# Last expert's final column part: combine through one fp32 matmul from a shared row buffer, with the output written in five parts

A Trainium2 kernel in raw Bass, reviewed for correctness before it was run.

## The reference

~~~python
import jax, jax.numpy as jnp
from jax import lax
import numpy as np
D_MODEL = 1024
BATCH = 1
SEQ = 256
DEPTH = 2
CONV_WIDTH = 512
CONV_HEADS = 8
CONV_HEAD_DIM = CONV_WIDTH // CONV_HEADS
CONV_K = 3
GMLP_WIDTH = 512
GMLP_HEADS = 4
GMLP_HEAD_DIM = GMLP_WIDTH // GMLP_HEADS
CHUNK = 128
MIX_WIDTH = CONV_WIDTH + GMLP_WIDTH
IN_PROJ_WIDTH = 3 * CONV_WIDTH + 2 * GMLP_WIDTH
D_FF_DENSE = 2816
N_EXPERTS = 8
TOP_K = 2
D_FF_EXPERT = 3584
N_DENSE = (DEPTH + 1) // 2
N_MOE = DEPTH // 2
ALPHA = (2 * DEPTH) ** 0.25
BETA = (8 * DEPTH) ** -0.25
LN_EPS = 1e-5
RMS_EPS = 1e-6
kernel_name = "hybrid_conv_sgu_moe_deepnorm"
def layer_norm(x, g, b):
    xf = x.astype(jnp.float32)
    mu = jnp.mean(xf, axis=-1, keepdims=True)
    var = jnp.mean(jnp.square(xf - mu), axis=-1, keepdims=True)
    return ((xf - mu) * lax.rsqrt(var + LN_EPS)).astype(x.dtype) * g + b
def head_rms_norm(y, n_heads, head_dim):
    bsz, s, _ = y.shape
    yf = y.astype(jnp.float32).reshape(bsz, s, n_heads, head_dim)
    yf = yf * lax.rsqrt(jnp.mean(jnp.square(yf), axis=-1, keepdims=True) + RMS_EPS)
    return yf.reshape(bsz, s, n_heads * head_dim).astype(y.dtype)
def causal_short_conv(h, w):
    hp = jnp.pad(h, ((0, 0), (CONV_K - 1, 0), (0, 0)))
    return w[0] * hp[:, :-2] + w[1] * hp[:, 1:-1] + w[2] * hp[:, 2:]
def chunked_spatial_gating(u, v, v_g, v_b, w_s, b_s):
    bsz, s, _ = v.shape
    v = layer_norm(v, v_g, v_b)
    v = v.reshape(bsz, s // CHUNK, CHUNK, GMLP_HEADS, GMLP_HEAD_DIM)
    causal = jnp.tril(jnp.ones((CHUNK, CHUNK), dtype=bool))
    w_causal = jnp.where(causal, w_s, jnp.zeros_like(w_s))
    z = jnp.einsum("hts,bnshd->bnthd", w_causal, v) + b_s.T[None, None, :, :, None]
    return u * z.reshape(bsz, s, GMLP_WIDTH)
def hybrid_mixer(x, w_in, conv_w, v_g, v_b, w_s, b_s, out_g, w_out):
    proj = x @ w_in
    b_gate, c_gate, h, u, v = jnp.split(
        proj, [CONV_WIDTH, 2 * CONV_WIDTH, 3 * CONV_WIDTH, 3 * CONV_WIDTH + GMLP_WIDTH], axis=-1)
    y_conv = b_gate * causal_short_conv(c_gate * h, conv_w)
    y_sg = chunked_spatial_gating(jax.nn.gelu(u, approximate=False), jax.nn.gelu(v, approximate=False),
                                  v_g, v_b, w_s, b_s)
    y = jnp.concatenate([head_rms_norm(y_conv, CONV_HEADS, CONV_HEAD_DIM),
                         head_rms_norm(y_sg, GMLP_HEADS, GMLP_HEAD_DIM)], axis=-1) * out_g
    return y @ w_out
def swiglu(x, wg, wu, wd):
    return (jax.nn.silu(x @ wg) * (x @ wu)) @ wd
def moe_swiglu(x, w_router, we_gate, we_up, we_down):
    logits = (x @ w_router).astype(jnp.float32)
    top_vals, top_idx = lax.top_k(logits, TOP_K)
    gates = jax.nn.softmax(top_vals, axis=-1)
    combine = jnp.einsum("bske,bsk->bse", jax.nn.one_hot(top_idx, N_EXPERTS, dtype=jnp.float32), gates)
    combine = combine.astype(x.dtype)
    out = jnp.zeros_like(x)
    for e in range(N_EXPERTS):
        out = out + combine[..., e:e + 1] * swiglu(x, we_gate[e], we_up[e], we_down[e])
    return out
def setup_inputs(seed: int = 0) -> dict:
    key = jax.random.key(seed)
    ks = jax.random.split(key, 24)
    n = jax.random.normal
    f32 = jnp.float32
    return {
        "x": n(ks[0], (BATCH, SEQ, D_MODEL), f32),
        "w_in": n(ks[1], (DEPTH, D_MODEL, IN_PROJ_WIDTH), f32) * D_MODEL ** -0.5,
        "conv_w": n(ks[2], (DEPTH, CONV_K, CONV_WIDTH), f32) * CONV_K ** -0.5,
        "v_g": 1.0 + 0.01 * n(ks[3], (DEPTH, GMLP_WIDTH), f32),
        "v_b": 0.01 * n(ks[4], (DEPTH, GMLP_WIDTH), f32),
        "w_s": n(ks[5], (DEPTH, GMLP_HEADS, CHUNK, CHUNK), f32) * CHUNK ** -0.5,
        "b_s": 1.0 + 0.01 * n(ks[6], (DEPTH, GMLP_HEADS, CHUNK), f32),
        "out_g": 1.0 + 0.01 * n(ks[7], (DEPTH, MIX_WIDTH), f32),
        "w_out": n(ks[8], (DEPTH, MIX_WIDTH, D_MODEL), f32) * (BETA * MIX_WIDTH ** -0.5),
        "ln1_g": 1.0 + 0.01 * n(ks[9], (DEPTH, D_MODEL), f32),
        "ln1_b": 0.01 * n(ks[10], (DEPTH, D_MODEL), f32),
        "ln2_g": 1.0 + 0.01 * n(ks[11], (DEPTH, D_MODEL), f32),
        "ln2_b": 0.01 * n(ks[12], (DEPTH, D_MODEL), f32),
        "w_gate": n(ks[13], (N_DENSE, D_MODEL, D_FF_DENSE), f32) * D_MODEL ** -0.5,
        "w_up": n(ks[14], (N_DENSE, D_MODEL, D_FF_DENSE), f32) * D_MODEL ** -0.5,
        "w_down": n(ks[15], (N_DENSE, D_FF_DENSE, D_MODEL), f32) * (BETA * D_FF_DENSE ** -0.5),
        "w_router": n(ks[16], (N_MOE, D_MODEL, N_EXPERTS), f32) * D_MODEL ** -0.5,
        "we_gate": n(ks[17], (N_MOE, N_EXPERTS, D_MODEL, D_FF_EXPERT), f32) * D_MODEL ** -0.5,
        "we_up": n(ks[18], (N_MOE, N_EXPERTS, D_MODEL, D_FF_EXPERT), f32) * D_MODEL ** -0.5,
        "we_down": n(ks[19], (N_MOE, N_EXPERTS, D_FF_EXPERT, D_MODEL), f32) * (BETA * D_FF_EXPERT ** -0.5),
    }
def reference(x, w_in, conv_w, v_g, v_b, w_s, b_s, out_g, w_out, ln1_g, ln1_b, ln2_g, ln2_b,
              w_gate, w_up, w_down, w_router, we_gate, we_up, we_down):
    for i in range(DEPTH):
        mix = hybrid_mixer(x, w_in[i], conv_w[i], v_g[i], v_b[i], w_s[i], b_s[i], out_g[i], w_out[i])
        x = layer_norm(ALPHA * x + mix, ln1_g[i], ln1_b[i])
        if i % 2 == 0:
            ffn = swiglu(x, w_gate[i // 2], w_up[i // 2], w_down[i // 2])
        else:
            ffn = moe_swiglu(x, w_router[i // 2], we_gate[i // 2], we_up[i // 2], we_down[i // 2])
        x = layer_norm(ALPHA * x + ffn, ln2_g[i], ln2_b[i])
    return x
_drawn_inputs = setup_inputs
def setup_inputs(seed=0):
    import zlib
    import numpy as np
    out = dict(_drawn_inputs(seed))
    spreads = {}
    factors = {'v_g': 8.0,
     'v_b': 8.0,
     'b_s': 8.0,
     'out_g': 8.0,
     'ln1_g': 3.076,
     'ln1_b': 2.963,
     'ln2_g': 3.458,
     'ln2_b': 3.134}
    for name, (base, spread) in spreads.items():
        noise = np.random.default_rng([zlib.crc32(name.encode()), seed]).standard_normal(out[name].shape)
        drawn = base * np.exp(spread * noise) if base else spread * noise
        out[name] = __import__('jax').numpy.asarray(drawn.astype(out[name].dtype))
    for name, factor in factors.items():
        out[name] = (out[name] * factor).astype(out[name].dtype)
    return out
~~~

## The kernel before

This version passed the check below.

Parts that the change does not touch are left out, as marked.

~~~python
import concourse.bass as bass
from concourse import mybir
from contextlib import ExitStack
P = 128
BANK = 512
DEPTH = 2
ALPHA = (2 * DEPTH) ** 0.25
LN_EPS = 1e-5
RMS_EPS = 1e-6
TINY = 2.0 ** -126
TOP_K = 2
def hybrid_trunk_kernel(nc, x_in, w_in, conv_w, v_g, v_b, w_s, b_s, out_g, w_out, ln1_g, ln1_b, ln2_g, ln2_b,
                        w_gate, w_up, w_down, w_router, we_gate, we_up, we_down, out):
    f32 = mybir.dt.float32
    f32r = mybir.dt.float32r
    i32 = mybir.dt.int32
    ALU = mybir.AluOpType
    ACT = mybir.ActivationFunctionType
    X = mybir.AxisListType.X
    ds = bass.ds
    _, TOK, D = x_in.shape
    NT = TOK // P
    KD = D // P
    CW = conv_w.shape[2]
    TAPS = conv_w.shape[1]
    CB = CW // P
    GW = v_g.shape[1]
    HEADS = w_s.shape[1]
    E = we_gate.shape[1]
    FF_D = w_gate.shape[2]
    FF_E = we_gate.shape[3]
    CONV_HD = 64
    PIECE = 2048
    RING = 6
    PARTS = 4
    HALF = 2 * P
    COL = 512
    MIX = 2 * 5 + 4
    GROUPS = FF_D // HALF
    STEPS = FF_E // COL
    N_STEPS = E * STEPS
    E_PIECES = 6 * STEPS
    MOE_PIECES = 6 * N_STEPS
    DENSE_AT = MIX
    MIX1_AT = DENSE_AT + 3 * GROUPS
    MOE_AT = MIX1_AT + MIX
    assert FF_D % HALF == 0 and FF_E % COL == 0 and STEPS > 5
    FIRST = ((0, 0, 2), (0, 2, 4), (0, 4, 6), (0, 6, 8), (1, 0, 4), (1, 4, 8))
# ... lines 49 to 59 left out
    with ctx:
        def sb(name, shape, dt=f32):
            return ctx.enter_context(nc.sbuf_tensor(name, shape, dt))
        def sem(name):
            return ctx.enter_context(nc.semaphore(name))
# ... lines 65 to 79 left out
        N_CHAN = DEPTH * (TAPS * CB + KD) + KD
# ... lines 81 to 91 left out
        with ExitStack() as mixers:
            def early(name, shape):
                return mixers.enter_context(nc.sbuf_tensor(name, shape, f32))
# ... lines 95 to 105 left out
        slot_rows = nc.dram_tensor("slot_rows", [(E - 1) * P, D], f32, kind="Internal").ap()
        token_rows = nc.dram_tensor("token_rows", [TOK, D], f32, kind="Internal").ap()
# ... lines 108 to 172 left out
        O_G = DEPTH * TAPS * CB
        O_B = O_G + DEPTH * KD
# ... lines 175 to 179 left out
        accp = ctx.enter_context(nc.psum_tensor("accp", [P, 4, BANK], f32))
        turn = ctx.enter_context(nc.psum_tensor("turn", [P, 4, BANK], f32))
# ... lines 182 to 227 left out
        slots_written, slots_read = sem("slots_written"), sem("slots_read")
        e_silu, e_h, e_hT, e_hT_hi, e_hT_lo, ys_kept, ys_written, scattered, acc_added = (
            sem(n) for n in ("e_silu", "e_h", "e_hT", "e_hT_hi", "e_hT_lo", "ys_kept", "ys_written", "scattered",
                             "acc_added"))
        rows_chosen, rows_loaded = sem("rows_chosen"), [sem(f"rows_loaded{k}") for k in range(TOP_K)]
        over_loaded, over_hi, over_split, over_used, over_pick, over_gathered, over_xg = (
            sem(n) for n in ("over_loaded", "over_hi", "over_split", "over_used", "over_pick", "over_gathered",
                             "over_xg"))
        over_silu, over_h, over_hT, over_hT_hi, over_hT_lo, over_ys_hi, over_ys, over_scattered, over_added = (
            sem(n) for n in ("over_silu", "over_h", "over_hT", "over_hT_hi", "over_hT_lo", "over_ys_hi", "over_ys",
                             "over_scattered", "over_added"))
        half_summed, last_ys_hi, last_ys = sem("half_summed"), sem("last_ys_hi"), sem("last_ys")
        row_mean, row_squares, out_scaled, out_ready = (
            sem(n) for n in ("row_mean", "row_squares", "out_scaled", "out_ready"))
        over_sums = sem("over_sums")
        out_written, dve_step = sem("out_written"), sem("dve_step")
        def upto(p):
            return p + 1
        def split_of(p):
            return (first_split, (4, 6)[p]) if p < 2 else (split_done, p - 1)
        def fills(p):
            doubled = p >= DENSE_AT and p % RING in (DENSE_AT % RING, (DENSE_AT + 1) % RING)
            return p // RING + (1 if p % RING > 1 else 0) + (1 if doubled else 0)
        def transposed(build, n, half=1):
            return 2 * (NT * build + n) + half + 1
        def added(j):
            return NT + j
        ROWS = [(n, k) for n in range(NT) for k in range(TOP_K)]
        ALL_ROWS = len(ROWS)
        def over_piece(e, j):
            return e * E_PIECES + (j + 1)
        def half_of(e, b):
            return 2 * (e - 2) + b
        def tokens_at(e, s):
            return (e + 1, s - 3) if s in (3, 4) and 0 < e < E - 1 else None
        LAST = [slice(0, BANK), slice(BANK, BANK + HALF), slice(BANK + HALF, D)]
        OUT_PARTS = [(n, slice(half * BANK, (half + 1) * BANK)) for n in range(NT) for half in range(2)]
        def last_bank(n, cols):
            return turn[:, 2 * n + (cols.start == BANK), :cols.stop - cols.start]
        def last_sum(cols):
            half, at = divmod(cols.start, BANK)
            return accp[:, half, at:at + cols.stop - cols.start]
        SCATTER = [(n, half) for n in range(NT) for half in range(2)]
        block = ctx.enter_context(nc.Block())
        @block.sync
        def _(sp):
            def load(p, src):
                if p >= RING:
                    sp.wait_ge(*split_of(p - RING))
                dst = raw[:, p % RING, :].rearrange("p (k f) -> p k f", k=src.shape[1])
                sp.dma_start(dst, src).then_inc(slot_filled[p % RING], 16)
            def half_rows(w, half, c0, width):
                return w[half * BANK:(half + 1) * BANK, c0:c0 + width].rearrange("(k p) f -> p k f", p=P)
            def columns(w, c0):
                return w[:, c0:c0 + HALF].rearrange("(k p) f -> p k f", p=P)
            def rows(w, r0):
                return w[r0:r0 + HALF, :].rearrange("(j p) d -> p j d", p=P)
            def mixer(at, l, between):
                for i, c0 in enumerate((3 * CW + GW, CW, 2 * CW, 0, 3 * CW)):
                    for half in range(2):
                        if i:
                            load(at + 2 * i + half, columns(w_in[l], c0 + half * HALF))
                        elif l:
                            load(at + half, half_rows(w_in[l], half, c0, GW))
                    between(i)
                for i in range(4):
                    load(at + 10 + i, rows(w_out[l], i * HALF))
            def small_inputs(i):
                if i == 2:
                    sp.dma_start(ws_raw, w_s.rearrange("l h t s -> t (l h) s")).then_inc(ws_loaded, 16)
                if i == 1:
                    for j, a in enumerate((v_g, v_b)):
                        sp.dma_start(v_rows[:, j, :], a[0].partition_broadcast(P)).then_inc(vrows_loaded, 16)
                if i == 3:
                    sp.dma_start(bs_rows[:], b_s.partition_broadcast(P)).then_inc(bs_loaded, 16)
                if i == 4:
                    for j, a in enumerate((ln1_g, ln1_b)):
                        sp.dma_start(ln_rows[:, j, :], a[0].partition_broadcast(P)).then_inc(ln_loaded, 16)
                    sp.dma_start(wr[:], w_router[0].rearrange("(k p) e -> p k e", p=P)).then_inc(wr_loaded, 16)
            def load_x(n):
                for half in range(2):
                    cols = slice(half * BANK, (half + 1) * BANK)
                    sp.dma_start(x[:, n, cols], x_in[0, n * P:(n + 1) * P, cols]).then_inc(x_loaded[n][half], 16)
            def load_first(p):
                src = columns(w_in[0], 3 * CW + GW + p * HALF)
                dst = raw[:, p, :].rearrange("p (k f) -> p k f", k=KD)
                for c, (piece, k0, k1) in enumerate(FIRST):
                    if piece == p:
                        sp.dma_start(dst[:, k0:k1, :], src[:, k0:k1, :]).then_inc(first_filled[c], 16)
# ... lines 317 to 321 left out
            for half in range(2):
                p = DENSE_AT + half
                sp.wait_ge(*split_of(p - RING))
                dst = raw[:, p % RING, :].rearrange("p (k i f) -> p k i f", k=KD // 2, i=2)
                for i, w in enumerate((w_gate, w_up)):
                    sp.dma_start(dst[:, :, i, :], half_rows(w[0], half, 0, HALF)).then_inc(slot_filled[p % RING], 16)
            for j in range(1, GROUPS):
# ... lines 329 to 347 left out
            for i, (n, cols) in enumerate(OUT_PARTS):
                sp.wait_ge(out_ready, i + 1)
                sp.dma_start(out[0, n * P:(n + 1) * P, cols], x[:, n, cols]).then_inc(out_written, 16)
            sp.wait_ge(out_written, 16 * len(OUT_PARTS))
        @block.gpsimd
        def _(pool):
# ... lines 354 to 362 left out
            def router_constants():
# ... lines 364 to 369 left out
                nc.gpsimd.iota(margin[:], pattern=[[-1, E], [1, E]], base=0, channel_multiplier=0,
                               allow_small_or_imprecise_dtypes=True).then_inc(before_ones, 1)
                pool.wait_ge(before_ones, 1)
                nc.gpsimd.affine_select(out=before_whole, in_=before_whole, compare_op=ALU.is_gt, fill=0.0, base=0,
# ... lines 374 to 402 left out
            def write_rows(e):
                pool.wait_ge(ys_kept, e + 1)
                pool.dma_start(slot_rows[e * P:(e + 1) * P, :], ys_rows[:]).then_inc(ys_written, 16)
            def fetch_tokens(e):
                pool.wait_ge(tokens_known, e // 2)
# ... lines 408 to 423 left out
            for j, (n, k) in enumerate(ROWS):
                if n:
                    pool.wait_ge(acc_added, added(j - TOP_K + 1))
                nc.gpsimd.indirect_dma_start((ys_rows, more_rows)[k][:], None, slot_rows, bass.IndirectOffsetOnAxis(
                    ap=rows_of[:, j:j + 1], axis=0)).then_inc(rows_loaded[k], 16)
# ... lines 429 to 431 left out
        def _(act):
# ... lines 433 to 439 left out
            def split_hi(p):
                act.wait_ge(slot_filled[p % RING], 16 * fills(p))
                if p >= PARTS:
                    act.wait_ge(piece_used, upto(p - PARTS))
                nc.scalar.copy(w_hi[:, p % PARTS, :], raw[:, p % RING, :]).then_inc(hi_done, 1)
            def splits(first, last):
                for p in range(first, last + 1):
# ... lines 447 to 449 left out
            def round_xT(build, n, half, source):
                nc.scalar.copy(xT_hi[:, 4 * half:4 * half + 4, n * P:(n + 1) * P], source).then_inc(xT_hi_ready, 1)
            def round_half(build, n, half):
                act.wait_ge(x_transposed, transposed(build, n, half))
# ... lines 454 to 457 left out
            def first_part(c):
                p, k0, k1 = FIRST[c]
                act.wait_ge(first_filled[c], 16)
                part = slice(k0 * HALF, k1 * HALF)
                nc.scalar.copy(w_hi[:, p, part], raw[:, p, part]).then_inc(first_hi, 1)
            def row_variance(number, n, to=squared):
                i = NT * number + n + 1
# ... lines 465 to 480 left out
            for l in range(DEPTH):
# ... lines 482 to 489 left out
                for i in range(2):
                    used(at + 2 + i)
                    nc.scalar.copy(cg[:, 2 * i:2 * i + 2, :],
                                   turn[:, 2 * i:2 * i + 2, HALF:BANK]).then_inc(cg_copied, 1)
                    split_hi(at + 6 + i)
                for i in range(2):
                    used(at + 4 + i)
                    nc.scalar.copy(q[:, 2 * i:2 * i + 2, 2:],
                                   turn[:, 2 * i:2 * i + 2, HALF:BANK]).then_inc(q_copied, 1)
                    split_hi(at + 8 + i)
                used(at + 6)
                nc.scalar.copy(y[:, 0:2, :], turn[:, 0:2, HALF:BANK]).then_inc(y_conv_copied, 1)
                split_hi(at + 10)
                for i in range(2):
# ... lines 504 to 521 left out
                def round_y(group, i):
                    act.wait_ge(y_normed, 4 * l + 2 * group + i + 1)
                    c = CB * group + 2 * i
                    nc.scalar.copy(y_hi[:, c:c + 2, :], y[:, c:c + 2, :]).then_inc(y_hi_ready, 1)
                if l == 0:
                    act.wait_ge(consts_ready, 1)
# ... lines 528 to 547 left out
                if l == 0:
# ... lines 549 to 555 left out
                    for j in range(GROUPS):
                        p = DENSE_AT + 3 * j + 3
                        if j == 0:
# ... lines 559 to 561 left out
                            act.wait_ge(h_turned, 1)
                            nc.scalar.copy(h_hi[:, 0], accp[:, 2, :].rearrange("p (b t) -> p b t", b=2)).then_inc(
                                h_hi_ready, 1)
                            split_hi(p + 2)
                            continue
                        used(dense_gate(j))
                        nc.scalar.copy(gate_rest, turn[:, 0:2, HALF:BANK]).then_inc(gate_copied, 1)
                        split_hi(p)
                        act.wait_ge(gate_summed, j)
                        nc.scalar.activation(silu_buf[:, j % 2], silu_buf[:, j % 2], ACT.Silu).then_inc(silu_ready, 1)
                        if j < GROUPS - 1:
                            used(dense_up(j))
                            nc.scalar.copy(up_rest, turn[:, 2:4, HALF:BANK]).then_inc(up_copied, 1)
                            split_hi(p + 1)
                        act.wait_ge(h_whole, j + 1)
                        nc.scalar.copy(h_hi[:, j % 2], h_buf[:, j % 2]).then_inc(h_hi_ready, 1)
                        split_hi(p + 2 if j < GROUPS - 1 else p + 1)
                    row_variance(1, 0)
# ... lines 580 to 585 left out
            for n in range(NT):
# ... lines 587 to 593 left out
                act.wait_ge(ln_norm, transposed(2, n, 1))
                nc.scalar.copy(x_hi[:, n, :], x[:, n, :]).then_inc(x_hi_ready, 1)
            split_hi(MOE_AT + 3)
            nc.scalar.preload_act_table(ACT.Exp)
            for b in range(4):
                act.wait_ge(gathered, b + 1)
                nc.scalar.copy(first_hi_tokens[:, 2 * b:2 * b + 2], pairs_hi[:, 2 * b:2 * b + 2]).then_inc(xg_hi_ready, 1)
            act.wait_ge(gap_ready, 1)
            nc.scalar.activation(exp_gap, gap, ACT.Exp).then_inc(gap_exp, 1)
# ... lines 603 to 606 left out
            def round_h(i):
                act.wait_ge(e_hT, i + 1)
                nc.scalar.copy(hT_hi[:], accp[:, 2, :]).then_inc(e_hT_hi, 1)
            def round_last_h():
                act.wait_ge(e_hT, N_STEPS)
                for half in range(2):
                    if half:
                        used(step_down(N_STEPS - 2) + 1)
                        act.wait_ge(e_hT_lo, N_STEPS)
                    cols = slice(half * HALF, (half + 1) * HALF)
                    nc.scalar.copy(hT_hi[:, cols], accp[:, 2, cols]).then_inc(e_hT_hi, 1)
            def keep_ys(e):
                used(step_down(STEPS * (e + 1) - 1) + 1)
                if e:
                    act.wait_ge(ys_written, 16 * e)
                nc.scalar.copy(ys_rows[:], y_sum).then_inc(ys_kept, 1)
            def copy_pick():
                act.wait_ge(slots_written, 1)
                nc.scalar.copy(pickT[:, 1, :], accp[:, 3, TOK:2 * TOK]).then_inc(slots_read, 1)
            def round_tokens(e, half):
                act.wait_ge(xg_turned, half_of(e, half) + 1)
                nc.scalar.copy(xg_hi[e % 2][:, 4 * half:4 * half + 4, :], misc_tokens).then_inc(xg_rounded, 1)
            def scale_tokens(n):
                act.wait_ge(x_lo_ready, NT + 1)
                act.wait_ge(tokens_written, 16 * NT)
                nc.scalar.activation(x[:, n, :], x[:, n, :], ACT.Copy, scale=ALPHA).then_inc(acc_added, 1)
            def after_up(i):
                e, s = divmod(i, STEPS)
                at = tokens_at(e, s)
                if at is not None:
                    round_tokens(*at)
                if e == 0 and s in (2, 3):
                    scale_tokens(s - 2)
                if s == 5 and e == E - 2:
                    copy_pick()
            def after_down(i):
                e, s = divmod(i, STEPS)
                if s == 0 and e:
                    keep_ys(e - 1)
            for i in range(N_STEPS):
                b = step_at(i)
                if i:
                    splits(b + 1, b + 2)
                    after_down(i - 1)
                    splits(b + 3, b + 4)
                silu_step(i)
                if i:
                    round_h(i - 1)
                    splits(b + 5, b + 6)
                else:
                    split_hi(b + 4)
                after_up(i)
            split_hi(MOE_AT + MOE_PIECES - 1)
            round_last_h()
            def finish_rounding():
                for c, cols in enumerate(LAST):
                    act.wait_ge(half_summed, c + 1)
                    nc.scalar.copy(ys_hi[:, cols], last_sum(cols)).then_inc(last_ys_hi, 1)
            def finish_variances():
                act.wait_ge(*split_of(MOE_AT + MOE_PIECES - 1))
                for n in range(NT):
                    row_variance(3, n, raw[:, 0, 0:D])
            def overflow(e):
                def load(j, src):
                    if j >= 2:
                        act.wait_ge(over_split, over_piece(e, j - 2))
                    act.dma_start(raw[:, j % 2, :].rearrange("p (k f) -> p k f", k=src.shape[1]),
                                  src).then_inc(over_loaded, 16)
                def round_piece(j):
                    act.wait_ge(over_loaded, e * (16 * E_PIECES) + 16 * (j + 1))
                    if j >= PARTS:
                        act.wait_ge(over_used, over_piece(e, j - PARTS))
                    nc.scalar.copy(w_hi[:, j % PARTS, :], raw[:, j % 2, :]).then_inc(over_hi, 1)
                wg, wu, wd = (w[0, ds(e, 1)].rearrange("o (k p) f -> p (o k) f", p=P) for w in (we_gate, we_up, we_down))
                act.wait_ge(over_gathered, e + 1)
                nc.scalar.copy(xg_hi[0], slots_hi).then_inc(over_xg, 1)
                nc.scalar.copy(xg_lo[0], slots_lo).then_inc(over_xg, 1)
                nc.scalar.copy(pickT[:, 0, :], accp[:, 3, 0:TOK]).then_inc(over_xg, 1)
                for s in range(STEPS):
                    for i, w in enumerate((wg, wu)):
                        for half in range(2):
                            load(6 * s + 2 * i + half,
                                 w[:, half * KD // 2:(half + 1) * KD // 2, s * COL:(s + 1) * COL])
                            round_piece(6 * s + 2 * i + half)
                    act.wait_ge(over_used, over_piece(e, 6 * s + 1))
                    nc.scalar.activation(silu_e[:, 0, :], turn[:, 0, :], ACT.Silu).then_inc(over_silu, 1)
                    act.wait_ge(over_hT, e * STEPS + (s + 1))
                    nc.scalar.copy(hT_hi[:], accp[:, 2, :]).then_inc(over_hT_hi, 1)
                    for half in range(2):
                        load(6 * s + 4 + half, wd[:, 4 * s + 2 * half:4 * s + 2 * half + 2, :])
                        round_piece(6 * s + 4 + half)
                act.wait_ge(over_used, over_piece(e, E_PIECES - 1))
                nc.scalar.copy(ys_hi[:], y_sum).then_inc(over_ys_hi, 1)
            fullest = act.value_load(most_i, min_val=0, max_val=TOK)
            with act.If(fullest <= P):
                finish_rounding()
                finish_variances()
            with act.Else():
                finish_rounding()
                act.wait_ge(*split_of(MOE_AT + MOE_PIECES - 1))
                act.wait_ge(acc_added, added(ALL_ROWS + NT * len(LAST)))
                with act.Fori(0, E) as e:
                    overflow(e)
                finish_variances()
        @block.vector
        def _(dve):
# ... lines 713 to 1066 left out
            def rest_of_tokens(e, half):
                dve.wait_ge(xg_rounded, half_of(e, half) + 1)
                ks = slice(4 * half, 4 * half + 4)
                rest_of(xg_lo[e % 2][:, ks, :], misc_tokens, xg_hi[e % 2][:, ks, :]).then_inc(xg_done, 1)
            def add_rows(j):
                n, k = ROWS[j]
                dve.wait_ge(acc_added, added(j))
                dve.wait_ge(rows_loaded[k], 16 * (n + 1))
                nc.vector.scalar_tensor_tensor(out=x[:, n, :], in0=(ys_rows, more_rows)[k][:],
                                               scalar=weight_of[:, j:j + 1], in1=x[:, n, :], op0=ALU.mult,
                                               op1=ALU.add).then_inc(acc_added, 1)
            def after_up(i):
                e, s = divmod(i, STEPS)
# ... lines 1080 to 1083 left out
                if e == 0 and s == 4:
                    nc.vector.tensor_copy(rows_of, row_of).then_inc(rows_chosen, 1)
                if e == E - 1 and 2 <= s < 2 + ALL_ROWS:
                    add_rows(s - 2)
                if s == STEPS - 1 and e % 2 == 0 and e < E - 2:
# ... lines 1089 to 1093 left out
                at = tokens_at(e, s)
                if at is not None:
                    rest_of_tokens(*at)
            for i in range(N_STEPS):
                b = step_at(i)
                if i:
                    splits(b + 1 if i > 1 else b + 2, b + 4)
                    rest_of_h(i - 1)
                    splits(b + 5, b + 6)
                else:
                    splits(b + 4, b + 5)
                times_up(i)
                after_up(i)
            split_lo(MOE_AT + MOE_PIECES - 1)
            rest_of_last_h()
            def finish_experts(means):
                dve.wait_ge(acc_added, added(ALL_ROWS))
                def rest_of_sums(c):
                    cols = LAST[c]
                    dve.wait_ge(last_ys_hi, c + 1)
                    rest_of(ys_lo[:, cols], last_sum(cols), ys_hi[:, cols]).then_inc(last_ys, 1)
                def add_last(c, n, sums):
                    cols = LAST[c]
                    dve.wait_ge(scattered, NT * c + n + 1)
                    nc.vector.scalar_tensor_tensor(out=x[:, n, cols], in0=last_bank(n, cols),
                                                   scalar=combine[:, n, E - 1:E], in1=x[:, n, cols], op0=ALU.mult,
                                                   op1=ALU.add, accum_out=sums).then_inc(acc_added, 1)
                rest_of_sums(0)
                rest_of_sums(1)
                for n in range(NT):
                    add_last(0, n, row_sums[:, 2 * n:2 * n + 1])
                for n in range(NT):
                    add_last(1, n, more_sums[:, n:n + 1])
                if means:
                    dve.wait_ge(acc_added, added(ALL_ROWS + 2 * NT))
                    step(nc.vector.tensor_tensor(row_sums[:, 0:4:2], row_sums[:, 0:4:2], more_sums, ALU.add))
                rest_of_sums(2)
                for n in range(NT):
                    add_last(2, n, row_sums[:, 2 * n + 1:2 * n + 2])
                    if means:
                        dve.wait_ge(acc_added, added(ALL_ROWS + 2 * NT + n + 1))
                        negative_mean(n)
            def finish_rows():
                dve.wait_ge(ln_reloaded, 32 * 3)
                dve.wait_ge(e_hT, N_STEPS)
                for n in range(NT):
                    dve.wait_ge(row_mean, NT * 3 + n + 1)
                    nc.vector.scalar_tensor_tensor(out=centred[:, n, :], in0=x[:, n, :], scalar=neg_mean[:, n:n + 1],
                                                   in1=ln_rows[:, 0, :], op0=ALU.add, op1=ALU.mult).then_inc(out_scaled, 1)
                for n, cols in OUT_PARTS:
                    dve.wait_ge(out_scaled, n + 1)
                    dve.wait_ge(ln_rstd, NT * 3 + n + 1)
                    nc.vector.scalar_tensor_tensor(out=x[:, n, cols], in0=centred[:, n, cols],
                                                   scalar=rstd[:, 2 + n:3 + n], in1=ln_rows[:, 1, cols],
                                                   op0=ALU.mult, op1=ALU.add).then_inc(out_ready, 1)
            def overflow(e):
                for n in range(NT):
                    last = nc.vector.tensor_scalar(pick[:, n, 0, :], slot_iota[:, P:TOK], slot_of[:, n, ds(e, 1)], None,
                                                   ALU.is_equal)
                last.then_inc(over_pick, 1)
                def rest_of_piece(j):
                    dve.wait_ge(over_hi, over_piece(e, j))
                    rest_of(w_lo[:, j % PARTS, :], raw[:, j % 2, :], w_hi[:, j % PARTS, :]).then_inc(over_split, 1)
                for s in range(STEPS):
                    for j in range(4):
                        rest_of_piece(6 * s + j)
                    dve.wait_ge(over_silu, e * STEPS + (s + 1))
                    dve.wait_ge(over_used, over_piece(e, 6 * s + 3))
                    nc.vector.tensor_tensor(h_e[:, 0, :], turn[:, 1, :], silu_e[:, 0, :], ALU.mult).then_inc(over_h, 1)
                    dve.wait_ge(over_hT_hi, e * STEPS + (s + 1))
# ... lines 1164 to 1167 left out
                rest_of(ys_lo[:], y_sum, ys_hi[:]).then_inc(over_ys, 1)
                for j, (n, half) in enumerate(SCATTER):
                    cols = slice(half * BANK, (half + 1) * BANK)
                    dve.wait_ge(over_scattered, e * 4 + (j + 1))
                    nc.vector.scalar_tensor_tensor(out=x[:, n, cols], in0=turn[:, j, :],
# ... lines 1173 to 1177 left out
            with dve.If(fullest <= P):
                finish_experts(True)
                finish_rows()
            with dve.Else():
                finish_experts(False)
                dve.wait_ge(acc_added, added(ALL_ROWS + NT * len(LAST)))
                with dve.Fori(0, E) as e:
                    overflow(e)
                for n in range(NT):
                    for c in range(2):
                        nc.vector.tensor_reduce(row_sums[:, 2 * n + c:2 * n + c + 1],
                                                x[:, n, c * BANK:(c + 1) * BANK], X, ALU.add).then_inc(over_sums, 1)
                    dve.wait_ge(over_sums, 2 * n + 2)
                    negative_mean(n)
                finish_rows()
        @block.tensor
        def _(pe):
# ... lines 1195 to 1345 left out
            for l in range(DEPTH):
# ... lines 1347 to 1407 left out
                for j in range(1, GROUPS):
                    for i, (p, summed) in enumerate(((dense_gate(j), gate_summed), (dense_up(j), up_summed))):
# ... lines 1410 to 1415 left out
                        if j == 1 and i == 0:
# ... lines 1417 to 1425 left out
                            nc.tensor.matmul(accp[:, 3, 0:E], ones[:].bitcast(f32), bias_part, start=True,
                                             stop=True).then_inc(bias_spread, 1)
                    if j == 1:
                        pe.wait_ge(bias_ready, 1)
# ... lines 1430 to 1434 left out
            COPIES = 8
# ... lines 1436 to 1453 left out
            nc.tensor.matmul(accp[:, 2, E:2 * E], before[:], mask[:, 1, :], start=True, stop=False)
            nc.tensor.matmul(accp[:, 2, E:2 * E], ones[:], mask[:, 0, :], start=False, stop=True).then_inc(pos_done, 1)
            nc.tensor.matmul(accp[:, 3, 0:E], ones[:], mask[:, 0, :], start=True, stop=False)
            nc.tensor.matmul(accp[:, 3, 0:E], ones[:], mask[:, 1, :], start=False, stop=True).then_inc(pos_done, 1)
            keep_clock(2, 0)
            def gather(part, to, k0, k1, which):
# ... lines 1460 to 1479 left out
            def half_down(half, w, first, last_one):
                wh, wl = [a.rearrange("p (j d) -> p j d", j=2) for a in w]
                for j in range(2):
                    at = (2 * half + j) * P
                    for c in range(2):
                        cols = slice(c * BANK, (c + 1) * BANK)
                        last = product(accp[:, c, :], [a[:, at:at + P] for a in (hT_hi, hT_lo)],
                                       (wh[:, j, cols], wl[:, j, cols]), first and j == 0, last_one and j == 1)
                return last
            def scatter(e, j, to):
                n, half = SCATTER[j]
                cols = slice(half * BANK, (half + 1) * BANK)
                for i, part in enumerate((ys_hi, ys_lo)):
                    last = nc.tensor.matmul(to, pickT[:, e % 2, n * P:(n + 1) * P], part[:, cols], start=(i == 0), stop=(i == 1))
                return last
            def rows_step(i, which):
# ... lines 1496 to 1498 left out
                              split(step_at(i) + 2 * which + half)).then_inc(piece_used, 1)
            def down(i):
                s = i % STEPS
                pe.wait_ge(e_hT_lo, i + 1)
                if i == 0:
                    pe.wait_ge(counts_ready, 1)
                for half in range(2):
                    if half and i == N_STEPS - 2:
                        pe.wait_ge(e_h, N_STEPS)
                        transpose_h(h_e[:, (N_STEPS - 1) % 2, :]).then_inc(e_hT, 1)
                    half_down(half, split(step_down(i) + half), s == 0 and half == 0,
                              s == STEPS - 1 and half == 1).then_inc(piece_used, 1)
            def last_down():
                first = step_down(N_STEPS - 1)
                for c, cols in enumerate(LAST):
                    for j in range(4):
                        if j % 2 == 0:
                            pe.wait_ge(e_hT_lo, N_STEPS + j // 2)
                            wh, wl = split_rows(first + j // 2)
                        if c == 2 and j == 0:
                            last_scatter(0)
                            pe.wait_ge(last_ys, 2)
                        if c == 2 and j == 2:
                            last_scatter(1)
                        at = slice(j * P, (j + 1) * P)
                        last = product(last_sum(cols), (hT_hi[:, at], hT_lo[:, at]),
                                       (wh[:, j % 2, cols], wl[:, j % 2, cols]), False, j == 3, skip_group_check=c == 2)
                    last.then_inc(half_summed, 1)
            def last_scatter(c):
                cols = LAST[c]
                pe.wait_ge(slots_read, 1)
                pe.wait_ge(last_ys, c + 1)
                if c == 2:
                    pe.wait_ge(acc_added, added(ALL_ROWS + NT))
                for n in range(NT):
                    for part in (ys_hi, ys_lo):
                        last = nc.tensor.matmul(last_bank(n, cols), pickT[:, 1, n * P:(n + 1) * P], part[:, cols],
                                                start=(part is ys_hi), stop=(part is ys_lo))
                    last.then_inc(scattered, 1)
            def sum_tokens(e):
                pe.wait_ge(pick_ready, e + 2)
                if e > 2:
                    pe.wait_ge(xg_done, half_of(e, 0))
                for i in range(2):
                    for n in range(NT):
                        last = nc.tensor.matmul(accp[:, 3, 2 * i:2 * i + 2], pick[:, n, i, :], token_ids[:, n, :],
                                                start=(n == 0), stop=(n == NT - 1))
                last.then_inc(tokens_summed, 1)
            def turn_tokens(e, half):
                pe.wait_ge(tokens_loaded, 16 * (e - 1))
                pe.wait_ge(tokens_known, e // 2)
                if half_of(e, half):
                    pe.wait_ge(xg_done, half_of(e, half))
                for k in range(4):
                    cols = slice((4 * half + k) * P, (4 * half + k + 1) * P)
                    last = nc.tensor.transpose(misc_tokens[:, k, :], more_rows[:, cols], ident[:])
                last.then_inc(xg_turned, 1)
            def after_up(i):
                e, s = divmod(i, STEPS)
                if s == 0 and e % 2 and e < E - 1:
                    sum_tokens(e + 1)
                at = tokens_at(e, s)
                if at is not None:
                    turn_tokens(*at)
                if s == 5 and e == E - 2:
                    pe.wait_ge(pick_ready, E)
                    pe.wait_ge(xg_done, half_of(E, 0))
                    transpose_pick(1).then_inc(slots_written, 1)
            def first_gate():
# ... lines 1568 to 1644 left out
            with pe.If(fullest > P):
                pe.wait_ge(acc_added, added(ALL_ROWS + NT * len(LAST)))
                with pe.Fori(0, E) as e:
                    overflow(e)
_INS = ["x", "w_in", "conv_w", "v_g", "v_b", "w_s", "b_s", "out_g", "w_out", "ln1_g", "ln1_b", "ln2_g", "ln2_b",
        "w_gate", "w_up", "w_down", "w_router", "we_gate", "we_up", "we_down"]
def kernel(**inputs):
# ... lines 1652 to 1656 left out
    for name in _INS:
        a = np.ascontiguousarray(inputs[name])
        arrays[f"in_{name}"] = a
        args.append(nc.dram_tensor(f"in_{name}", a.shape, mybir.dt.from_np(a.dtype), kind="ExternalInput").ap())
    shape = arrays["in_x"].shape
    out = nc.dram_tensor("out_x", shape, mybir.dt.float32, kind="ExternalOutput").ap()
# ... lines 1663 to 1666 left out
~~~

## The change

The tail of the last expert is shortened. For its final 256 columns the high/low rounding chain gives way to a plain fp32 copy into `ys_rows`, which is free by then. ScalarE copies the first 128 columns and VectorE the other 128, and one fp32 matmul per token tile replaces the two rounded ones. The output of the second token tile is also cut finer, so that the last store is shorter.

~~~diff
--- before.py
+++ after.py
@@ -260,9 +260,11 @@
             return 2 * (e - 2) + b
         def tokens_at(e, s):
             return (e + 1, s - 3) if s in (3, 4) and 0 < e < E - 1 else None
         LAST = [slice(0, BANK), slice(BANK, BANK + HALF), slice(BANK + HALF, D)]
-        OUT_PARTS = [(n, slice(half * BANK, (half + 1) * BANK)) for n in range(NT) for half in range(2)]
+        OUT_PARTS = [(0, slice(0, BANK)), (0, slice(BANK, D)), (1, slice(0, BANK)), (1, LAST[1]), (1, LAST[2])]
+        ys_whole = ys_rows
+        LAST_HALVES = [slice(a, a + P) for a in (LAST[2].start, LAST[2].start + P)]
         def last_bank(n, cols):
             return turn[:, 2 * n + (cols.start == BANK), :cols.stop - cols.start]
         def last_sum(cols):
             half, at = divmod(cols.start, BANK)
@@ -658,11 +660,14 @@
                 after_up(i)
             split_hi(MOE_AT + MOE_PIECES - 1)
             round_last_h()
             def finish_rounding():
-                for c, cols in enumerate(LAST):
+                for c, cols in enumerate(LAST[:2]):
                     act.wait_ge(half_summed, c + 1)
                     nc.scalar.copy(ys_hi[:, cols], last_sum(cols)).then_inc(last_ys_hi, 1)
+                act.wait_ge(half_summed, len(LAST))
+                act.wait_ge(acc_added, added(ALL_ROWS))
+                nc.scalar.copy(ys_whole[:, LAST_HALVES[0]], last_sum(LAST_HALVES[0])).then_inc(last_ys_hi, 1)
             def finish_variances():
                 act.wait_ge(*split_of(MOE_AT + MOE_PIECES - 1))
                 for n in range(NT):
                     row_variance(3, n, raw[:, 0, 0:D])
@@ -1123,12 +1128,13 @@
                 for n in range(NT):
                     add_last(0, n, row_sums[:, 2 * n:2 * n + 1])
                 for n in range(NT):
                     add_last(1, n, more_sums[:, n:n + 1])
+                dve.wait_ge(half_summed, len(LAST))
+                nc.vector.tensor_copy(ys_whole[:, LAST_HALVES[1]], last_sum(LAST_HALVES[1])).then_inc(last_ys, 1)
                 if means:
                     dve.wait_ge(acc_added, added(ALL_ROWS + 2 * NT))
                     step(nc.vector.tensor_tensor(row_sums[:, 0:4:2], row_sums[:, 0:4:2], more_sums, ALU.add))
-                rest_of_sums(2)
                 for n in range(NT):
                     add_last(2, n, row_sums[:, 2 * n + 1:2 * n + 2])
                     if means:
                         dve.wait_ge(acc_added, added(ALL_ROWS + 2 * NT + n + 1))
@@ -1528,10 +1534,15 @@
                 cols = LAST[c]
                 pe.wait_ge(slots_read, 1)
                 pe.wait_ge(last_ys, c + 1)
                 if c == 2:
+                    pe.wait_ge(last_ys_hi, c + 1)
                     pe.wait_ge(acc_added, added(ALL_ROWS + NT))
                 for n in range(NT):
+                    if c == 2:
+                        nc.tensor.matmul(last_bank(n, cols), pickT[:, 1, n * P:(n + 1) * P].bitcast(f32),
+                                         ys_whole[:, cols], start=True, stop=True).then_inc(scattered, 1)
+                        continue
                     for part in (ys_hi, ys_lo):
                         last = nc.tensor.matmul(last_bank(n, cols), pickT[:, 1, n * P:(n + 1) * P], part[:, cols],
                                                 start=(part is ys_hi), stop=(part is ys_lo))
                     last.then_inc(scattered, 1)
~~~

## The check

The check is the build for the chip, then a run in the instruction-level simulator with its race detector on. The run must end, and the outputs must be finite and agree with the reference within bounds. The ways it can end:

A. it passes
B. a data race: two accesses to the same memory (SBUF, PSUM or DRAM) that nothing orders, a PSUM bank conflict among them
C. a semaphore race: a wait that different increments can meet, or an increment or clear that is not ordered with a wait and can change what the wait sees
D. deadlock or hang: instructions wait on each other for ever, whether the build finds the cycle, the simulator stops, or the run times out
E. NaN or inf turns up in an output or on the way
F. wrong values: finite, but they differ from the reference by more than the check allows
G. a read of memory that was never written or still holds another tile's data, or an access out of bounds
H. the build refuses the kernel: no space, an operand or instruction that the hardware rules do not allow, or a check of the builder such as low-precision accumulation
I. the chip stops the program with an error

## The review, before the run

**Counts.**
- `last_ys_hi` still reaches 3: two from the `LAST[:2]` loop and one from the `ys_whole` copy.
- `last_ys` still reaches 3: `rest_of_sums(0)`, `rest_of_sums(1)` and the new `tensor_copy`.
- `scattered` still gets one increment per tile in part 2, so `NT * c + n + 1` gives 5 and 6.
- `OUT_PARTS` has five entries. SyncE waits for `i + 1` and then `16 * len(OUT_PARTS)`, and VectorE walks the same list. The five slices cover both tiles once.

**Deadlock.** VectorE now waits for `half_summed` 3 before `last_ys` 3. TensorE reaches `half_summed` 3 through `last_scatter(0)` and `last_scatter(1)`, which need `last_ys` only at 1 and 2. ScalarE needs `acc_added` 6, which VectorE's row additions reach before `finish_experts`. There is no cycle.

**Reuse of `ys_rows`.** Its last users are the indirect gathers (`rows_loaded[0]`) and the `add_rows` reads. ScalarE waits for `added(ALL_ROWS)` = 2 + 4 = 6, which follows both. VectorE did those reads itself and waits for the same value at the top of `finish_experts`. The two writers take columns 768:896 and 896:1024. TensorE waits for `last_ys` 3 and `last_ys_hi` 3, so it sees both halves.

**`turn` banks.** Part 2 goes to banks 0 and 2, columns 0:256. The kept wait `added(ALL_ROWS + NT)` = 8 shows that `add_last(0, n)` has read them. VectorE reads banks 1 and 3 for part 1, so there is no clash.

**Types and numerics.** `pickT[...].bitcast(f32)` follows `ones[:].bitcast(f32)` in earlier code. It assumes a 4-byte `pickT`, whose declaration is not shown. Selecting with 0 and 1 in fp32 is at least as accurate as high plus low. `start=True, stop=True` suits a single matmul.

**`accp` bank 1: the place that deserves the least trust.** `last_sum(LAST_HALVES[0])` is `accp[:, 1, 256:384]` and `last_sum(LAST_HALVES[1])` is `accp[:, 1, 384:512]`. Both lie in one 2 KiB bank and cover all 128 partitions.

ScalarE reads the first after `act.wait_ge(half_summed, len(LAST))` and `act.wait_ge(acc_added, added(ALL_ROWS))`. VectorE reads the second after `dve.wait_ge(half_summed, len(LAST))`. ScalarE signals `last_ys_hi` 3 and VectorE signals `last_ys` 3, but only TensorE waits for those values. Nothing orders the two reads.

They should also overlap in time. By the time `half_summed` reaches 3, VectorE has little left of its part 0 and part 1 additions. Both engines are then released by the same TensorE increment.

The columns are disjoint and both accesses are reads, so no bytes race. The Trainium skill's "PSUM — Partial Sum Buffer" page nevertheless counts this as a collision. Two engines on one bank and 32-partition quadrant at once conflict, ScalarE read against VectorE read included, even at disjoint columns.

The earlier code kept this rule:
- In the old tail, VectorE read bank 1 only after `dve.wait_ge(last_ys_hi, c + 1)`, that is, after ScalarE's read.
- `round_last_h` makes ScalarE wait for `e_hT_lo` `N_STEPS` before it reads the second half of `accp[:, 2]`. No data dependency visible in the code needs that wait. It keeps ScalarE away while VectorE reads the first half of the bank.

The new pair has no such edge. VectorE waiting for `last_ys_hi` 3 before its copy would supply one. The remaining doubt is whether the race detector reports a pair of reads in one bank.

Chances: A 0.18, B 0.73, C 0.02, D 0.02, E 0.005, F 0.015, G 0.01, H 0.015, I 0.005.

Forecast: B

## The result

The version failed with a data race.

~~~text
PsumBankConflict: PSUM bank conflict (core 0): Activation READ(accp) and the earlier DVE READ(accp) both use PSUM bank 1, partitions 0-31, and nothing orders them: the earlier instruction is DVE instruction #819 and engine Activation is only synchronized with DVE instructions through #814. Two engines may not access one 2048-byte PSUM bank within the same 32-partition quadrant at the same time, reads included and whether or not their bytes overlap (here partitions 0-127 on DVE and 0-127 on Activation): the bank is one single-ported RAM per partition and the hardware does not arbitrate. On trn2 the NEFF runs to completion and NRT reports TRAINIUM_NC_ERROR_TYPE_PSUM_COLLISION (NRT_EXEC_COMPLETED_WITH_ERR, code 1004), a colliding read can return corrupted data and a colliding Activation or DVE write is mostly dropped; measured for every pairing of a PE write, an Activation read or write and a DVE read or write in one block, clean across quadrants and across banks. Order the two with a semaphore wait, or put them on different banks. (neuron-cc's scheduler fences such pairs, in a pass concourse does not run; Tile serializes the accesses to each PSUM bank.)
Prior Instruction I-5023 : DVE TensorCopy wait:S[half_summed]>=3 out=[dt.float32@ys_rows_set+896:[[1024, 128], [1, 128]]] in=[dt.float32@accp_set+896:[[2048, 128], [1, 128]]]  update:S[last_ys]++1
Current Instruction I-2754 : ACT TensorCopy wait:S[acc_added]>=6 out=[dt.float32@ys_rows_set+768:[[1024, 128], [1, 128]]] in=[dt.float32@accp_set+768:[[2048, 128], [1, 128]]]  update:S[last_ys_hi]++1
~~~

## The repair

A later version passed the same check. Against the failing version:

~~~diff
--- before.py
+++ after.py
@@ -257,19 +257,18 @@
         def over_piece(e, j):
             return e * E_PIECES + (j + 1)
         def half_of(e, b):
             return 2 * (e - 2) + b
         def tokens_at(e, s):
             return (e + 1, s - 3) if s in (3, 4) and 0 < e < E - 1 else None
         LAST = [slice(0, BANK), slice(BANK, BANK + HALF), slice(BANK + HALF, D)]
         OUT_PARTS = [(0, slice(0, BANK)), (0, slice(BANK, D)), (1, slice(0, BANK)), (1, LAST[1]), (1, LAST[2])]
         ys_whole = ys_rows
-        LAST_HALVES = [slice(a, a + P) for a in (LAST[2].start, LAST[2].start + P)]
         def last_bank(n, cols):
             return turn[:, 2 * n + (cols.start == BANK), :cols.stop - cols.start]
         def last_sum(cols):
             half, at = divmod(cols.start, BANK)
             return accp[:, half, at:at + cols.stop - cols.start]
         SCATTER = [(n, half) for n in range(NT) for half in range(2)]
         block = ctx.enter_context(nc.Block())
         @block.sync
         def _(sp):
@@ -660,19 +659,19 @@
                 after_up(i)
             split_hi(MOE_AT + MOE_PIECES - 1)
             round_last_h()
             def finish_rounding():
                 for c, cols in enumerate(LAST[:2]):
                     act.wait_ge(half_summed, c + 1)
                     nc.scalar.copy(ys_hi[:, cols], last_sum(cols)).then_inc(last_ys_hi, 1)
                 act.wait_ge(half_summed, len(LAST))
                 act.wait_ge(acc_added, added(ALL_ROWS))
-                nc.scalar.copy(ys_whole[:, LAST_HALVES[0]], last_sum(LAST_HALVES[0])).then_inc(last_ys_hi, 1)
+                nc.scalar.copy(ys_whole[:, LAST[2]], last_sum(LAST[2])).then_inc(last_ys_hi, 1)
             def finish_variances():
                 act.wait_ge(*split_of(MOE_AT + MOE_PIECES - 1))
                 for n in range(NT):
                     row_variance(3, n, raw[:, 0, 0:D])
             def overflow(e):
                 def load(j, src):
                     if j >= 2:
                         act.wait_ge(over_split, over_piece(e, j - 2))
                     act.dma_start(raw[:, j % 2, :].rearrange("p (k f) -> p k f", k=src.shape[1]),
@@ -1123,20 +1122,18 @@
                     nc.vector.scalar_tensor_tensor(out=x[:, n, cols], in0=last_bank(n, cols),
                                                    scalar=combine[:, n, E - 1:E], in1=x[:, n, cols], op0=ALU.mult,
                                                    op1=ALU.add, accum_out=sums).then_inc(acc_added, 1)
                 rest_of_sums(0)
                 rest_of_sums(1)
                 for n in range(NT):
                     add_last(0, n, row_sums[:, 2 * n:2 * n + 1])
                 for n in range(NT):
                     add_last(1, n, more_sums[:, n:n + 1])
-                dve.wait_ge(half_summed, len(LAST))
-                nc.vector.tensor_copy(ys_whole[:, LAST_HALVES[1]], last_sum(LAST_HALVES[1])).then_inc(last_ys, 1)
                 if means:
                     dve.wait_ge(acc_added, added(ALL_ROWS + 2 * NT))
                     step(nc.vector.tensor_tensor(row_sums[:, 0:4:2], row_sums[:, 0:4:2], more_sums, ALU.add))
                 for n in range(NT):
                     add_last(2, n, row_sums[:, 2 * n + 1:2 * n + 2])
                     if means:
                         dve.wait_ge(acc_added, added(ALL_ROWS + 2 * NT + n + 1))
                         negative_mean(n)
             def finish_rows():
@@ -1527,21 +1524,20 @@
                         if c == 2 and j == 2:
                             last_scatter(1)
                         at = slice(j * P, (j + 1) * P)
                         last = product(last_sum(cols), (hT_hi[:, at], hT_lo[:, at]),
                                        (wh[:, j % 2, cols], wl[:, j % 2, cols]), False, j == 3, skip_group_check=c == 2)
                     last.then_inc(half_summed, 1)
             def last_scatter(c):
                 cols = LAST[c]
                 pe.wait_ge(slots_read, 1)
-                pe.wait_ge(last_ys, c + 1)
+                pe.wait_ge(*((last_ys, c + 1) if c < 2 else (last_ys_hi, c + 1)))
                 if c == 2:
-                    pe.wait_ge(last_ys_hi, c + 1)
                     pe.wait_ge(acc_added, added(ALL_ROWS + NT))
                 for n in range(NT):
                     if c == 2:
                         nc.tensor.matmul(last_bank(n, cols), pickT[:, 1, n * P:(n + 1) * P].bitcast(f32),
                                          ys_whole[:, cols], start=True, stop=True).then_inc(scattered, 1)
                         continue
                     for part in (ys_hi, ys_lo):
                         last = nc.tensor.matmul(last_bank(n, cols), pickT[:, 1, n * P:(n + 1) * P], part[:, cols],
                                                 start=(part is ys_hi), stop=(part is ys_lo))
~~~

## Which parts matter

Each of these was run through the same check:

- only the part of the repair at lines 669 to 669 (from `nc.scalar.copy(ys_whole[:, LAST_HALVES[0]], last_sum(LAST_HALVES[0])).`) of the failing version: failed with a data race, as before
- only the part of the repair at lines 1132 to 1133 (from `dve.wait_ge(half_summed, len(LAST))`) of the failing version: deadlocked ("DeadlockException: Deadlock detected! / simulate(): machine quiescent with 17 timeline(s) still parked — deadlock: /   core 0 I-12568: parked on SemWait { wait: SyncWait { sync_type: semaphore, id: 245, ant_name: Some("last_ys"), wait_mode: sem_ge_imm, wait_value: Some(3), wait_reg: None }, receive_overhead_ns: 12 }")
- only the part of the repair at lines 1536 to 1538 (from `pe.wait_ge(last_ys, c + 1)`) of the failing version: failed with a data race, as before
- the repair without its part at lines 266 to 266 (from `LAST_HALVES = [slice(a, a + P) for a in (LAST[2].start, LAST[2].start `) of the failing version: passed the check
- the repair without its part at lines 1536 to 1538 (from `pe.wait_ge(last_ys, c + 1)`) of the failing version: deadlocked ("DeadlockException: Deadlock detected! / simulate(): machine quiescent with 17 timeline(s) still parked — deadlock: /   core 0 I-12568: parked on SemWait { wait: SyncWait { sync_type: semaphore, id: 245, ant_name: Some("last_ys"), wait_mode: sem_ge_imm, wait_value: Some(3), wait_reg: None }, receive_overhead_ns: 12 }")

## Why

**The two reads.** The change splits the last 256 columns of the expert's sum into two 128-column copies on two engines.
- ScalarE runs `nc.scalar.copy(ys_whole[:, LAST_HALVES[0]], last_sum(LAST_HALVES[0])).then_inc(last_ys_hi, 1)`.
- VectorE runs `nc.vector.tensor_copy(ys_whole[:, LAST_HALVES[1]], last_sum(LAST_HALVES[1])).then_inc(last_ys, 1)`.

`LAST[2]` starts at 512 + 256 = 768, so the halves start at 768 and 896. `last_sum` divides by `BANK`: both give bank 1, at columns 256 and 384. The message names the same places, `accp_set+768` and `accp_set+896`, on 128 partitions each. The bytes are disjoint, but the bank and all four quadrants are shared.

**What ScalarE knows about VectorE.** Before its copy ScalarE waits for `half_summed` 3 and for `acc_added` 6. TensorE posts `half_summed` 3 only after passing `pe.wait_ge(last_ys, 2)`, so ScalarE is ordered behind `rest_of_sums(1)`. VectorE then issues four `add_last` calls, two for part 0 and two for part 1, and then the new copy.

The tool's numbers fit this. ScalarE is synchronized through #814 and the copy is #819, which leaves #815 to #818 for the four calls. That #814 is `rest_of_sums(1)` is inferred from this count.

In the other direction, VectorE's copy waits for `half_summed` 3, which TensorE posts without hearing of ScalarE's third copy. The two completions, `last_ys_hi` 3 and `last_ys` 3, are awaited only by TensorE. The reads are therefore unordered both ways.

**What cures it.** The repair deletes VectorE's copy (lines 1132 to 1133) and lets ScalarE copy all of `LAST[2]` (line 669). One engine then reads those columns, so the conflicting pair is gone. This is a cure, not a silenced check. VectorE's earlier bank 1 read, `rest_of_sums(1)`, stays ordered through `last_ys` 2 and `half_summed` 3.

Deleting the copy leaves `last_ys` at 2, so TensorE's wait must change too (lines 1536 to 1538). The runs show that the two go together. With only the deletion, or with the repair less its wait, the run deadlocks on `last_ys` 3. In code order, TensorE in `last_scatter(2)` stands at `pe.wait_ge(last_ys, c + 1)`, before its two part 2 matmuls. VectorE, past its last `last_ys` increment, finishes its part 0 and part 1 additions and comes to `add_last(2, 0, ...)`. That call waits for `scattered` 5, which only those matmuls post. No remaining instruction raises `last_ys`.

**The other lines.** Changing only line 669, or only the wait, still races. Line 669 is needed for the values: with the old line and `LAST_HALVES` kept, nothing would copy columns 896:1024 of the sum into `ys_rows` (the repair without this line was not run). Removing `LAST_HALVES` is tidying; the repair passed without that part.

**Not settled.** With only line 669 changed, both engines also write `ys_rows` columns 896:1024; the run does not say which pair was reported. Keeping the split and adding `dve.wait_ge(last_ys_hi, 3)` before VectorE's copy would order the two reads, and the printed waits show no cycle. That was not run.

## On a chip

Yes, it can fail there when the two copies overlap in time. The Trainium skill's "PSUM — Partial Sum Buffer" page reports that a ScalarE read against a VectorE read in one bank and quadrant, disjoint columns included, raised `PSUM_COLLISION` on every measured execute of streams made to overlap, and that colliding readers mostly get wrong data; the tool message names the same error and says that a colliding read can return corrupted data. Nothing shown settles whether these two copies would overlap on a given run.

## The review in hindsight

The review was right in both cause and letter. The deciding step was turning `last_sum(LAST_HALVES[0])` and `last_sum(LAST_HALVES[1])` into bank and column numbers and then asking who waits for each completion: "only TensorE waits for those values."

It also did not stop at disjoint bytes or at both accesses being reads, and it compared the new pair with the old tail, where `dve.wait_ge(last_ys_hi, c + 1)` kept the two engines apart.

One argument was weaker than it sounded. "They should also overlap in time" rests on a guess about how much VectorE work remains, with no timing behind it. The report needs only the missing order, as its wording "nothing orders them" shows.

The added wait it proposed is a different fix from the one that passed, and it was not run.

## What to carry to other kernels

When a PSUM evacuation is split between ScalarE and VectorE, reduce each slice to bank and quadrant first. Disjoint columns of one bank and quadrant still conflict, reads against reads included. A common producer and a common consumer do not order the two readers: look for a wait by one reader on the other's completion, direct or through another engine, or use different banks. When one of the copies is removed, recount the semaphore it raised; here deleting VectorE's copy alone turned the race into a deadlock.
